# A change to a kernel

A Trainium2 kernel in raw Bass. Each change is traced through the code before it is run; then its result is given, and at the end why.

## The inputs

From the reference program:

~~~python
D_MODEL = 1024
BATCH = 1
SEQ = 256
DEPTH = 2
GRID_W = 64
CTX_LEN = 256
EPS = 1e-6
NEG_INF = -1e30
D_A = 1024
K_A = 3
N_HEADS = 8
N_KV = 2
HEAD_DIM = 128
GROUP = N_HEADS // N_KV
Q_W = N_HEADS * HEAD_DIM
KV_W = N_KV * HEAD_DIM
WINDOW = 128
BLOCK = 128
ROPE_THETA = 10000.0
D_C = 1024
K_C = 4
LRU_BLOCKS = 8
LRU_BS = D_C // LRU_BLOCKS
LRU_C = 8.0
D_D = 1024
K_D = 31
N_BRANCH = 4
D_FF = -(-8 * D_MODEL // (3 * 256)) * 256
SPLIT_SIZES = (D_A, D_A, D_A, Q_W, KV_W, KV_W, D_C, D_C, D_D, D_D, N_BRANCH * D_MODEL)
N_IN = 3 * D_A + Q_W + 2 * KV_W + 2 * D_C + 2 * D_D + N_BRANCH * D_MODEL
kernel_name = 'hybrid_parallel_dit_block'
_drawn_inputs = setup_inputs
def setup_inputs(seed: int = 0) -> dict:
    key = jax.random.key(seed)
    ks = iter(jax.random.split(key, 40))
    f32 = jnp.float32
    def nrm(shape, scale):
        return jax.random.normal(next(ks), shape, f32) * scale
    u = jax.random.uniform(next(ks), (DEPTH, 2, D_C), f32, 0.9, 0.999)
    s = u ** (1.0 / LRU_C)
    lam = jnp.log(s) - jnp.log1p(-s)
    return {
        'x': nrm((BATCH, SEQ, D_MODEL), 1.0),
        'c': nrm((BATCH, D_MODEL), 1.0),
        'ctx': nrm((BATCH, CTX_LEN, D_MODEL), 1.0),
        'c_ctx': nrm((D_MODEL,), 1.0),
        'w_mod': nrm((DEPTH, D_MODEL, 6 * D_MODEL), 0.5 * D_MODEL ** -0.5),
        'b_mod': nrm((DEPTH, 6 * D_MODEL), 0.02),
        'g_mix': 1.0 + nrm((DEPTH, D_MODEL), 0.02),
        'w_in': nrm((DEPTH, D_MODEL, N_IN), D_MODEL ** -0.5),
        'conv_a': nrm((DEPTH, K_A, D_A), K_A ** -0.5),
        'sink': nrm((DEPTH, N_HEADS), 0.5),
        'conv_c': nrm((DEPTH, K_C, D_C), K_C ** -0.5),
        'conv_c_b': nrm((DEPTH, D_C), 0.02),
        'lru_wa': nrm((DEPTH, 2, LRU_BLOCKS, LRU_BS, LRU_BS), LRU_BS ** -0.5),
        'lru_ba': nrm((DEPTH, 2, D_C), 0.02),
        'lru_wx': nrm((DEPTH, 2, LRU_BLOCKS, LRU_BS, LRU_BS), LRU_BS ** -0.5),
        'lru_bx': nrm((DEPTH, 2, D_C), 0.02),
        'lru_lam': lam,
        'conv_d': nrm((DEPTH, K_D, D_D), K_D ** -0.5),
        'conv_d_b': nrm((DEPTH, D_D), 0.02),
        'ln_d_g': 1.0 + nrm((DEPTH, D_D), 0.02),
        'ln_d_b': nrm((DEPTH, D_D), 0.02),
        'w_a_out': nrm((DEPTH, D_A, D_MODEL), D_A ** -0.5),
        'w_b_out': nrm((DEPTH, Q_W, D_MODEL), Q_W ** -0.5),
        'w_c_out': nrm((DEPTH, D_C, D_MODEL), D_C ** -0.5),
        'w_d_out': nrm((DEPTH, D_D, D_MODEL), D_D ** -0.5),
        'w_out': nrm((DEPTH, D_MODEL, D_MODEL), D_MODEL ** -0.5),
        'g_ffn': 1.0 + nrm((DEPTH, D_MODEL), 0.02),
        'w_ffn_in': nrm((DEPTH, D_MODEL, 2 * D_FF), D_MODEL ** -0.5),
        'w_ffn_out': nrm((DEPTH, D_FF, D_MODEL), D_FF ** -0.5),
        'g_final': 1.0 + nrm((D_MODEL,), 0.02),
    }
def setup_inputs(seed=0):
    import zlib
    import numpy as np
    out = dict(_drawn_inputs(seed))
    spreads = {}
    factors = {'g_mix': 3.714,
     'sink': 8.0,
     'lru_ba': 48.656,
     'lru_bx': 37.798,
     'conv_d_b': 38.489,
     'ln_d_g': 64.0,
     'ln_d_b': 64.0,
     'g_ffn': 7.502,
     'g_final': 8.419,
     'conv_c_b': 3.563}
    for name, (base, spread) in spreads.items():
        noise = np.random.default_rng([zlib.crc32(name.encode()), seed]).standard_normal(out[name].shape)
        drawn = base * np.exp(spread * noise) if base else spread * noise
        out[name] = jnp.asarray(drawn.astype(out[name].dtype))
    for name, factor in factors.items():
        out[name] = (out[name] * factor).astype(out[name].dtype)
    return out
~~~

## The kernel

This version passes the check below. Parts that the changes do not touch are left out, as marked.

~~~python
from contextlib import ExitStack
import numpy as np
import concourse.bass as bass
from concourse import mybir
P = 128
F32 = mybir.dt.float32
F32R = mybir.dt.float32r
ALU = mybir.AluOpType
ACT = mybir.ActivationFunctionType
AX = mybir.AxisListType
ds = bass.ds
DEPTH = 2
# ... lines 13 to 15 left out
NC = 256
NT = NX + NC
# ... lines 18 to 20 left out
TAPS_A, TAPS_C, TAPS_D = 3, 4, 31
# ... lines 22 to 63 left out
LAYER_SLABS = sum(n for _, n in STAGES)
# ... lines 65 to 74 left out
ATTENTION = [[("t0", 8), ("t1", 10), ("o0", 11), ("t2", 13), ("o1", 14), ("o2", 16)],
             [("t0", 12), ("t1", 14), ("o0", 16), ("o1", 16)]]
class Steps:
    def __init__(self, sem, names, base=0):
        self.sem = sem
        self.names = names.split()
        self.base = base
    def at(self, n, name):
        return n * len(self.names) + (self.base + self.names.index(name) + 1)
def build(nc, stream, modw, lruw, xT, cT, prm, rope, consts, outT):
    with ExitStack() as ctx:
# ... lines 86 to 94 left out
        S = sb("S", KC * NT)
        G = sb("G", KC * GW)
        CD = sb("CD", KC * NT)
        PADA = sb("PADA", 2 * GW)
# ... lines 99 to 112 left out
        LT = sb("LT", 5 * 16)
# ... lines 114 to 116 left out
        SM = sb("SM", 3 * 14)
        PS = ctx.enter_context(nc.psum_tensor("PS", [P, 8, 512], F32))
# ... lines 119 to 128 left out
        PR = [tmp(4), PADA[:, 0:NT]]
# ... lines 130 to 150 left out
        def bank(b, w=NT, a=0):
# ... lines 152 to 162 left out
        hi_done = [sem(f"hi_done{s}") for s in range(2)]
        lo_done = [[sem(f"lo_done{h}_{s}") for s in range(2)] for h in range(2)]
        tile_done = [sem(f"tile_done{s}") for s in range(2)]
        slab_out = [sem(f"slab_out{s}") for s in range(2)]
        mod_loaded = [sem(f"mod_loaded{s}") for s in range(2)]
        mod_used = [sem(f"mod_used{s}") for s in range(2)]
        mod_copied = sem("mod_copied")
        mod_cols = sem("mod_cols")
        in_loaded, par_loaded, lru_loaded = sem("in_loaded"), sem("par_loaded"), sem("lru_loaded")
        x_loaded, rope_loaded = [sem(f"x_loaded{j}") for j in range(2)], sem("rope_loaded")
        first_loaded = [sem(f"first_loaded{j}") for j in range(MOD_FIRST // 2)]
        table_set = sem("table_set")
        out_stored = sem("out_stored")
        eps_set, sigmoid_c, silu_c, sel_sum = sem("eps_set"), sem("sigmoid_c"), sem("silu_c"), sem("sel_sum")
        def stage_sems(l):
            a = {}
            def st(name, names=""):
                a[name] = Steps(sem(f"{name}_{l}"), names)
            def both(name, names, turns):
                a[name] = Steps(sem(name), names) if l == 0 else Steps(L[0][name].sem, names, turns * len(names.split()))
            st("lam_a", "abs exp")
            st("lam_v", "pos den inv z z2 p6 p5 p4 p3 p2 p1 p0 log sp c0 c1 hb")
            first = " ".join(f"m0_{p} m1_{p} a0_{p} a1_{p}" for p in range(KC // 2)) + " pad" if l == 0 else "m0 m1 a0 a1"
            st("mod_v", f"b2 {first} m2 m3 m4 m5 a2 a3")
            for nm in ("n1", "n2"):
                for eng in "apvhs":
                    st(f"{nm}_{eng}")
            st("cf_a", "ru sq th")
            st("cf_v", "u0 u1 u2 u3 p")
            st("ci_a", "r0 r1 i0 i1 t0 t1 a0 a1")
            st("ci_s", "s0 s1")
            st("ci_v", "iu0 iu1 w0 w1")
            st("ci_r", "b0 b1 h0 h1 rec y")
            st("ci_h", "zh")
            st("ci_l", "zl")
            st("ci_p", "gates")
            st("ac_a", "c" if l else "c zh")
            st("ac_v", "c0 c1 c2" if l else "g c0 c1 c2")
            st("cd")
            both("bz_h", "z", KC)
            both("bz_l", "z", KC)
            st("ab_a", "z0 z1")
            st("ab_v", "p0 l0 l1" if l else "e0 e1 p0 p1 l0")
            for nm in ("co", "ao", "do"):
                both(f"{nm}_a", "sg", KC)
            st("bo_a", "sg")
            both("ao_v", "t", KC)
            both("do_v", "t", KC)
            st("bo_v", "s")
            st("kv_a", "c0 v0 x0 x1")
            st("kv_v", "a0 a1 b0 s0 b1 s1")
            st("kv_p", "r0 r1")
            st("q_a", "c0 c1 x0 x1" if l == 0 else "c0 c1")
            st("q_v", "a0 b0 s0 b1 s1")
            st("q_p", "r0 r1")
# ... lines 218 to 225 stand in the diff
            st("ln_v", " ".join(["mu"] + [f"c{k}" for k in tiles] + ["rstd", "n0"]
                                + [f"n{k} s{k - 1}" for k in tiles if k > 0] + [f"s{KC - 1}"]))
            st("ln_a", " ".join([f"q{k}" for k in tiles] + ["rms"] + [f"g{k}" for k in tiles]))
            st("ln_p", "mean var")
            st("ln_h")
            st("ln_l")
            st("pad_v")
            st("ws_a")
            st("ws_v")
            for nm in ("wo", "fo"):
                st(f"{nm}_v", "x0")
            for f in range(len(FF_PARTS)):
                both(f"fi{f}_a", "sg zh", FF_PARTS[f])
                both(f"fi{f}_v", "p z", FF_PARTS[f])
            return a
        L = []
        for l in range(DEPTH):
            L.append(stage_sems(l))
        fin_a, fin_p, fin_v, fin_s = sem("fin_a"), sem("fin_p"), sem("fin_v"), sem("fin_s")
        block = ctx.enter_context(nc.Block())
        def all_out(e, l, stage):
            for s in range(2):
                e.wait_ge(slab_out[s], pair_base(l, stage) + 1)
        def read(e, l, stage):
            for s in range(2):
                e.wait_ge(tile_done[s], 2 * pair_base(l, stage))
        def out_of(e, l, stage, n):
            e.wait_ge(slab_out[n % 2], pair_base(l, stage) + n // 2 + 2)
        def residual_of(name):
            return "wo" if name == "w_out" else "fo"
        def seqs_of(l):
            return 2 if l == 0 else 1
        @block.sync
        def _(sp):
            def load(n, s):
                sp.dma_start(RAW[:, s * SLAB:(s + 1) * SLAB], slab_of(stream, n)).then_inc(raw_loaded[s], 16)
            def load_mod(n, s):
                sp.dma_start(CD[:, s * SLAB:(s + 1) * SLAB], slab_of(modw, n)).then_inc(mod_loaded[s], 16)
            def slab_of(t, n):
                return t[n] if isinstance(n, int) else t[ds(n, 1)]
            sp.dma_start(CIN[:, :], cT).then_inc(in_loaded, 16)
            sp.dma_start(CST[:, :], consts).then_inc(par_loaded, 16)
            sp.dma_start(PRM[:, :], prm).then_inc(par_loaded, 16)
            for j in range(2):
                part = slice(j * KC // 2 * NT, (j + 1) * KC // 2 * NT)
                sp.dma_start(X[:, part], xT[:, part]).then_inc(x_loaded[j], 16)
            load(0, 0)
            for j, n in enumerate(MOD_ORDER):
                sp.dma_start(MOD_HOMES[j], slab_of(modw, n)).then_inc(first_loaded[j // 2], 16)
            sp.wait_ge(mod_used[0], 2)
            load(1, 1)
            sp.dma_start(ROPE[:, :], rope).then_inc(rope_loaded, 16)
            for l in range(DEPTH):
                for s in range(2):
                    sp.wait_ge(mod_used[s], MOD_FIRST // 2 if l == 0 else (l + 1) * NMOD // 2)
# ... lines 281 to 314 left out
        def _(pool):
# ... lines 316 to 337 left out
        def _(pe):
# ... lines 339 to 446 left out
            def keep_warm(count):
                for _ in range(count):
# ... lines 449 to 494 left out
            for l in range(DEPTH):
# ... lines 496 to 538 left out
                units = 3 if l == 0 else 2
                dv, da, dp = a["di_v"], a["di_a"], a["di_p"]
                def scores(n, u, kv, s):
# ... lines 542 to 545 left out
                    else:
                        for q in range(2):
                            last = mm(bank(6, NC, q * NC), QS[s][2 + q],
                                      KT[kv][:, NX:NT], True, True)
                    last.then_inc(a["di_s"].sem, 1)
                def turn(n, u):
                    pe.wait_ge(dv.sem, dv.at(n, f"q{u}"))
                    for q in range(4):
                        last = nc.tensor.transpose(bank(4 + u, P, q * P), PR[u % 2][:, q * P:(q + 1) * P], IDENT)
                    last.then_inc(dp.sem, 1)
                def weigh(n, u, kv):
                    pe.wait_ge(da.sem, da.at(n, f"t{u}"))
                    if u < 2:
                        for q in range(4):
                            last = mm(bank(7, P, u * P), VT[kv][q], PT[u][:, q * P:(q + 1) * P], q == 0, q == 3)
                    else:
                        for q in range(2):
                            for r in range(2):
                                last = mm(bank(7, P, NX + q * P), VT[kv][2 + r],
                                          PT[0][:, (2 * q + r) * P:(2 * q + r + 1) * P], r == 0, r == 1)
                    last.then_inc(dp.sem, 1)
                b = pair_base(l, "q")
                slab(b, 0, [(H, W), (H, W)], halves=1)
                for n in range(1, 4):
                    slab(b + n // 2, n % 2, [(H, W), (H, W)], halves=1)
                    if n == 1:
                        pe.wait_ge(a["kv_v"].sem, a["kv_v"].at(0, "s1"))
                    if n == 3:
                        for u in range(2):
                            scores(0, u, 0, 0)
                        pe.wait_ge(a["q_v"].sem, a["q_v"].at(0, "s1"))
                    rotate(a["q_a"], a["q_p"], n - 1, (n - 1) % 2)
                pe.wait_ge(a["q_v"].sem, a["q_v"].at(1, "s1"))
                rotate(a["q_a"], a["q_p"], 3, 1)
                b = pair_base(l, "d_in")
                for n in range(HEADS):
                    kv, s = n // (HEADS // KVH), n % 2
                    parts = list(ATTENTION[l])
                    if n == 0:
                        parts = [("s2", 4)] + parts if units == 3 else parts
                    else:
                        for u in range(units):
                            scores(n, u, kv, s)
                    begin(b + n // 2, s, 1)
                    done = 0
                    for x, steps in parts + [("", 2 * KC)]:
                        for done in range(done, steps):
                            t, k = divmod(done, KC)
                            if done == KC // 2:
                                second_half(b + n // 2, s)
                            last = products(s, t, H, W, k)
                            if k == KC - 1:
                                last.then_inc(tile_done[s], 1)
                        done = steps
                        if x and x[0] == "s":
                            pe.wait_ge(a["q_v"].sem, a["q_v"].at(2, "s1"))
                            scores(n, 2, kv, s)
                        elif x:
                            turn(n, int(x[1])) if x[0] == "t" else weigh(n, int(x[1]), kv)
                stage(l, "c_out", [(H, W), (Z, W)], before=lambda k: pe.wait_ge(a["ci_l"].sem, k + 1), pairs=(0, 3))
                b = pair_base(l, "c_out") + 3
                for s in range(2):
                    slab(b, s, [(H, W), (Z, W)], order=(1, 0) if s else (0, 1), halves=1)
                stage(l, "b_out", [(H, W), (Z, W)], before=lambda k: pe.wait_ge(a["bz_l"].sem, a["bz_l"].at(k, "z")))
                stage(l, "a_cu", [(H, W), (H, W)])
                stage(l, "a_b", [(H, W), (H, W)])
                lv, la, lp = a["ln_v"], a["ln_a"], a["ln_p"]
                stage(l, "a_out", [(H, W), (Z, W)], before=lambda k: pe.wait_ge(a["ab_v"].sem, a["ab_v"].at(k // 2, f"l{k % 2}")) if l else out_of(pe, l, "a_b", k // 2),
                      pairs=(0, 1))
                cd = a["cd"]
                pe.wait_ge(cd.sem, KC * TAPS_D)
                for k in range(KC):
                    last = mm(bank(4, W), ONES, row(CD, k, W), k == 0, k == KC - 1)
                last.then_inc(lp.sem, 1)
                stage(l, "a_out", [(H, W), (Z, W)], pairs=(1, 2))
                pe.wait_ge(la.sem, la.at(0, f"q{KC - 1}"))
                for k in range(KC):
                    last = mm(seqs(bank(5, W), seqs_of(l)), ONES, padded(k, seqs_of(l)), k == 0, k == KC - 1)
                last.then_inc(lp.sem, 1)
                stage(l, "a_out", [(H, W), (Z, W)], pairs=(2, 3))
                b = pair_base(l, "a_out") + 3
                for s in range(2):
                    slab(b, s, [(H, W), (Z, W)], order=(1, 0) if s else (0, 1), halves=1)
                stage(l, "d_out", [(H, W), (Z, W)], before=lambda k: pe.wait_ge(a["ln_l"].sem, k + 1), pairs=(0, 3))
                b = pair_base(l, "d_out") + 3
                use = MOD_IN[0, "d_out"][1] - 2 * MOD_IN[0, "d_out"][2] + 6
                for s in range(2):
                    slab(b, s, [(H, W), (Z, W)], mods=[(r, use + s) for r in range(2)] if l == 0 else [],
                         order=(1, 0) if s else (0, 1), halves=1)
                stage_and_sums(l, "w_out", KC, lambda k: pe.wait_ge(a["ws_v"].sem, k + 1), l, "n2", W, W)
                pe.wait_ge(a["mod_v"].sem, a["mod_v"].at(0, "m5"))
                mod_base[0] = 2 * NMOD * 2
                for f, nf in enumerate(FF_PARTS):
                    stage(l, f"ff_in{f}", [(H, W), (H, W)], ready=(a["n2_h"].sem, seqs_of(l)) if f == 0 else None)
                    if f < len(FF_PARTS) - 1:
                        stage(l, f"ff_out{f}", [(Z, W), (Z, W)], nf, before=lambda k, f=f: out_of(pe, l, f"ff_in{f}", k))
                    else:
                        stage_and_sums(l, f"ff_out{f}", nf, lambda k, f=f: out_of(pe, l, f"ff_in{f}", k), l + 1, "n1", W, W)
        @block.scalar
        def _(act):
            def fn(out, in_, f, **kw):
                return nc.scalar.activation(out, in_, f, **kw)
            def high(m, s):
                act.wait_ge(raw_loaded[s], 16 * m + 16)
                for h in range(2):
                    x = slice(s * SLAB + h * HALF, s * SLAB + (h + 1) * HALF)
                    fn(WH[:, x], RAW[:, x], ACT.Copy).then_inc(hi_done[s], 1)
            def tiles(m, s, t=1):
                act.wait_ge(tile_done[s], 2 * m + (t + 1))
            warmed = [0]
            def table(f):
                if warmed[0]:
                    act.wait_ge(table_set, warmed[0])
                fn(WARM[:, :], EPSC, f).then_inc(table_set, 1)
                warmed[0] += 1
            def mod_copy(q, u):
# ... lines 662 to 751 left out
            norm_root(0, "n1", 2)
            for p in range(MOD_FIRST // 2):
                mod_copy(p, p)
                norm_high(0, "n1", 0, 2, range(2 * p, 2 * p + 2))
            for l in range(DEPTH):
                a = L[l]
                C = seqs_of(l)
                W = C * NX
                if l > 0:
                    norm_root(l, "n1", 2)
                    high(pair_base(l, "c_in"), 1)
                    norm_high(l, "n1", 0, 2)
# ... lines 764 to 836 left out
                def q_in(n, s, m):
# ... lines 838 to 840 left out
                    if l == 0:
                        for t in range(2):
                            fn(row(CD, 2 * n + t, NC, NX), bank(2 * s + t, NC, NX), ACT.Copy).then_inc(qs, 1)
# ... lines 844 to 846 left out
                dv, da, dp = a["di_v"], a["di_a"], a["di_p"]
                units = 3 if l == 0 else 2
                def stage_q(n, s):
                    fn(row(S, 2 + s, W), row(CD, n, W), ACT.Copy).then_inc(a["di_qs"].sem, 1)
                for n in range(4):
# ... lines 852 to 857 left out
                    if n == 2:
                        act.wait_ge(a["q_v"].sem, a["q_v"].at(0, "s0"))
                        stage_q(0, 0)
                        table(ACT.Exp)
                def probs(n, u):
                    sm = 14 * u
                    act.wait_ge(dv.sem, dv.at(n, f"n{u}"))
                    if u < 2:
                        fn(PR[u], bank(4 + u), ACT.Exp, scale=SCALE, bias=SM[:, sm + 4:sm + 5],
                           accum_out=SM[:, sm + 6:sm + 7]).then_inc(da.sem, 1)
                    else:
                        for q in range(2):
                            fn(PR[0][:, q * NC:(q + 1) * NC], bank(6, NC, q * NC), ACT.Exp, scale=SCALE,
                               bias=SM[:, sm + 4 + q:sm + 5 + q], accum_out=SM[:, sm + 6 + q:sm + 7 + q]).then_inc(da.sem, 1)
                    act.wait_ge(dv.sem, dv.at(n, f"f{u}"))
                    q = 2 if u == 2 else 1
                    fn(SM[:, sm + 8:sm + 8 + q], SM[:, sm + 8:sm + 8 + q], ACT.Exp).then_inc(da.sem, 1)
# ... lines 875 to 877 left out
                def d_in(n, s, m, more=True):
                    def turned(u):
                        act.wait_ge(dp.sem, dp.at(n, f"t{u}"))
                        if u == 2:
                            act.wait_ge(dp.sem, dp.at(n, "o0"))
                        fn(PT[u % 2], bank(4 + u), ACT.Copy).then_inc(da.sem, 1)
# ... lines 884 to 888 left out
                    turned(0)
                    if units == 3:
                        probs(n, 2)
                    turned(1)
                    if units == 3:
                        turned(2)
# ... lines 895 to 897 left out
                    act.wait_ge(dp.sem, dp.at(n, f"o{units - 1}"))
                    act.wait_ge(a["di_qs"].sem, n + 1)
                    fn(row(CD, n, W), bank(7, W), ACT.Copy).then_inc(da.sem, 1)
                    tiles(m, s)
                    fn(padded(n, C), seqs(bank(2 * s + 1, W), C), ACT.Tanh, scale=0.5).then_inc(da.sem, 1)
# ... lines 903 to 905 left out
                act.wait_ge(a["q_v"].sem, a["q_v"].at(2, "s1"))
# ... lines 907 to 915 left out
                act.wait_ge(da.sem, da.at(KC - 1, "zh"))
# ... lines 917 to 991 left out
                stage_and_squares(l, "w_out", l, "n2", W)
                norm_root(l, "n2", C)
                high(pair_base(l, "ff_in0"), 1)
                table(ACT.Sigmoid)
                norm_high(l, "n2", 24, C)
                for f in range(len(FF_PARTS)):
# ... lines 998 to 1005 left out
                    else:
                        if l + 1 < DEPTH:
                            decay(l + 1)
                        stage_and_squares(l, f"ff_out{f}", l + 1, "n1", W)
# ... lines 1010 to 1012 left out
        def _(dve):
            V = nc.vector
            def tt(out, x, y, op):
                return V.tensor_tensor(out, x, y, op)
            def stt(out, x, sc, y, op0, op1):
                return V.scalar_tensor_tensor(out, x, sc, y, op0, op1)
            def ts(out, x, s1, s2, op0, op1=None):
                return V.tensor_scalar(out, x, s1, s2, op0, op1) if op1 is not None else V.tensor_scalar(out, x, s1, None, op0)
            MUL, ADD, SUB, MAX = ALU.mult, ALU.add, ALU.subtract, ALU.max
# ... lines 1022 to 1035 left out
            def low(m, s):
                dve.wait_ge(hi_done[s], 2 * m + 2)
                x = slice(s * SLAB + HALF, (s + 1) * SLAB)
                tt(WL[:, x], RAW[:, x], WH[:, x].bitcast(F32), SUB).then_inc(lo_done[1][s], 1)
            def z_low(n, w, src):
                return tt(row(ZL, n, w), src, row(ZH, n, w).bitcast(F32), SUB)
            def inverse(done, chunks):
                V.reciprocal(tmp(0, chunks, 2 * chunks), tmp(0, 0, chunks)).then_inc(done, 1)
                dve.wait_ge(done, 1)
                for c in range(chunks):
                    ts(tmp(1, c * P, (c + 1) * P), IDENT, tmp(0, chunks + c, chunks + c + 1), None, MUL).then_inc(done, 1)
            def decay_rates(l):
                la, lv = L[l]["lam_a"], L[l]["lam_v"]
                k0, y, pos, z, z2 = (LT[:, 0:16], LT[:, 16:32], LT[:, 32:48], LT[:, 48:64], LT[:, 64:80])
                dve.wait_ge(la.sem, 2)
                ts(pos, par(l, "lam", 0, 16), -1.0, 0.0, MUL, MAX).then_inc(lv.sem, 1)
                ts(k0, y, 2.0, None, ADD).then_inc(lv.sem, 1)
                dve.wait_ge(lv.sem, lv.at(0, "den"))
                V.reciprocal(z, k0).then_inc(lv.sem, 1)
                dve.wait_ge(lv.sem, lv.at(0, "inv"))
                tt(z, z, y, MUL).then_inc(lv.sem, 1)
                dve.wait_ge(lv.sem, lv.at(0, "z"))
                tt(z2, z, z, MUL).then_inc(lv.sem, 1)
                dve.wait_ge(lv.sem, lv.at(0, "z2"))
                ts(k0, z2, 1.0 / 15, None, MUL).then_inc(lv.sem, 1)
                for j in range(6, 0, -1):
                    dve.wait_ge(lv.sem, lv.at(0, f"p{j}"))
                    stt(k0, k0, 1.0 / (2 * j + 1), z2, ADD, MUL).then_inc(lv.sem, 1)
                dve.wait_ge(lv.sem, lv.at(0, "p0"))
                stt(k0, k0, 1.0, z, ADD, MUL).then_inc(lv.sem, 1)
                dve.wait_ge(lv.sem, lv.at(0, "log"))
                stt(k0, k0, 2.0, pos, MUL, ADD).then_inc(lv.sem, 1)
                dve.wait_ge(lv.sem, lv.at(0, "sp"))
                for j, f in enumerate((-4.0, 2.0)):
                    ts(LC[:, 16 * j:16 * j + 16], k0, f, None, MUL).then_inc(lv.sem, 1)
                ts(HB, par(l, "ba", 0, 32), 0.5, None, MUL).then_inc(lv.sem, 1)
                dve.wait_ge(lv.sem, lv.at(0, "hb"))
            V.memset(EPSC, EPS).then_inc(eps_set, 1)
            V.memset(EPS4, 4 * EPS).then_inc(eps_set, 1)
            V.memset(SILC[:, :], 0.0).then_inc(eps_set, 1)
            dve.wait_ge(eps_set, 3)
            dve.wait_ge(sigmoid_c, 1)
            tt(SILC[:, 30:30 + 32 * KC].rearrange("p (k c) -> p k c", c=32)[:, :, 0:2], CIN[:, :].rearrange("p (k c) -> p k c", c=2),
               SG[:, :].rearrange("p (k c) -> p k c", c=2), MUL).then_inc(silu_c, 1)
            dve.wait_ge(par_loaded, 32)
            for g in range(1, 4):
                if g > 1:
                    dve.wait_ge(sel_sum, g - 1)
                tt(SELB[:, :], SELB[:, :] if g > 1 else IDENT[:, 0:2 * MOD_BATCH], IDENT[:, 32 * g:32 * g + 2 * MOD_BATCH], ADD)\
                    .then_inc(*((silu_c, 1) if g == 3 else (sel_sum, 1)))
            for l in range(DEPTH):
                a = L[l]
                C = seqs_of(l)
                W = C * NX
                mv = a["mod_v"]
                def modulation(lo, hi, cols, names, which, g, off):
                    dve.wait_ge(mod_cols, cols)
                    for c in range(2):
                        tt(MOD[:, c * 48 + lo:c * 48 + hi], PS[:, 4, 0:96].rearrange("p (n c) -> p c n", c=2)[:, c, lo:hi],
                           par(l, "b_mod", lo, hi - lo), ADD).then_inc(mv.sem, 1)
                    dve.wait_ge(mv.sem, mv.at(0, names[0]))
                    for c in range(2 if names[1] else 0):
                        stt(AMP[:, (2 * which + c) * KC:(2 * which + c + 1) * KC],
                            MOD[:, c * 48 + off:c * 48 + off + KC], 1.0, par(l, g, 0, KC), ADD, MUL).then_inc(mv.sem, 1)
                    if names[1]:
                        dve.wait_ge(mv.sem, mv.at(0, names[1]))
                ts(BD2[:, :], par(l, "conv_d_b", 0, KC), 2.0, None, MUL).then_inc(mv.sem, 1)
# ... lines 1103 to 1106 left out
                if l == 0:
# ... lines 1108 to 1110 left out
                    for k in range(1, KC):
# ... lines 1112 to 1114 left out
                        tt(tmp(1), tmp(1), SQUARES[k % 2], ADD).then_inc(sums, 1)
                    rows = G[:, :].rearrange("p (k n) -> p k n", n=GW)
                    V.memset(rows[:, KC - 1:KC, PAD + NX:PAD + NX + 2 * PAD], 0.0).then_inc(slab_out[0], 1)
                    V.memset(rows[:, KC - 1:KC, GW - PAD:GW], 0.0).then_inc(slab_out[1], 1)
                    inverse_root("n1", 2)
                    nv, na, nh = a["n1_v"].sem, a["n1_a"].sem, a["n1_h"].sem
                    for p in range(KC // 2):
                        dve.wait_ge(mod_cols, p + 1)
                        for c in range(2):
                            tt(MOD[:, c * 48:c * 48 + 16].rearrange("p (h n) -> p h n", h=2)[:, :, 2 * p:2 * p + 2],
                               PS[:, 4, 0:32].rearrange("p (h n c) -> p c h n", h=2, c=2)[:, c, :, 2 * p:2 * p + 2],
                               par(l, "b_mod", 0, 16).rearrange("p (h n) -> p h n", h=2)[:, :, 2 * p:2 * p + 2], ADD).then_inc(mv.sem, 1)
                        dve.wait_ge(mv.sem, mv.at(0, f"m1_{p}"))
                        for c in range(2):
                            stt(AMP[:, c * KC + 2 * p:c * KC + 2 * p + 2], MOD[:, c * 48 + 8 + 2 * p:c * 48 + 10 + 2 * p], 1.0,
                                par(l, "g_mix", 2 * p, 2), ADD, MUL).then_inc(mv.sem, 1)
# ... lines 1131 to 1135 left out
                        for k in range(2 * p, 2 * p + 2):
                            for c in range(2):
                                dve.wait_ge(na, KC + 1 + 2 * k + c + 1)
                                stt(row(HL, k, NX, c * NX), row(S, k, NX, c * NX), MOD[:, c * 48 + k:c * 48 + k + 1],
                                    row(HH, k, NX, c * NX).bitcast(F32), ADD, SUB).then_inc(nh, 1)
                    V.memset(rows[:, :, 0:PAD], 0.0)
                    V.memset(rows[:, 0:KC - 1, PAD + NX:PAD + NX + 2 * PAD], 0.0)
                    V.memset(rows[:, 0:KC - 1, GW - PAD:GW], 0.0).then_inc(mv.sem, 1)
                    dve.wait_ge(mv.sem, mv.at(0, "pad"))
                    decay_rates(0)
                else:
                    modulation(0, 16, mod_batch(DEPTH * NMOD - 1)[0] + 1, ("m1", "a1"), 0, "g_mix", 8)
# ... lines 1148 to 1150 left out
                def norm(nm, which, shift, c_all):
# ... lines 1152 to 1159 left out
                    def lows(k):
                        for c in range(c_all):
                            dve.wait_ge(na, KC + 1 + k * c_all + c + 1)
                            stt(row(HL, k, NX, c * NX), bank(2 + 2 * (k % 2) + c, NX),
                                MOD[:, c * 48 + shift + k:c * 48 + shift + k + 1],
                                row(HH, k, NX, c * NX).bitcast(F32), ADD, SUB).then_inc(nh, 1)
# ... lines 1166 to 1170 left out
                if l > 0:
                    inverse_root("n1", 2)
                    norm("n1", 0, 0, 2)
                def conv(out, src_at, n, c, name, taps, step, first_bias=None, some=None):
                    o = seqs(out, c)
                    for k in some or range(taps):
                        src, w = src_at(k - taps // 2), par(l, name, n + 8 * k)
                        if k == 0 and first_bias is not None:
                            ins = ts(o, src, w, first_bias, MUL, ADD)
                        elif k == 0:
                            ins = ts(o, src, w, None, MUL)
                        else:
                            ins = stt(o, src, w, o, MUL, ADD)
                        step(k, ins)
# ... lines 1185 to 1187 left out
                def lows(n):
                    s, m = n % 2, b + n // 2
                    for h in range(2):
                        dve.wait_ge(hi_done[s], 2 * m + (h + 1))
                        x = slice(s * SLAB + h * HALF, s * SLAB + (h + 1) * HALF)
                        tt(WL[:, x], RAW[:, x], WH[:, x].bitcast(F32), SUB).then_inc(lo_done[h][s], 1)
                def front(n):
# ... lines 1195 to 1199 left out
                    def tap(k, ins):
                        ins.then_inc(fv.sem, 1)
# ... lines 1202 to 1206 left out
                    stt(padded(n, C), seqs(tmp(4, 0, W), C), 1.0 / GELU_A, seqs(bank(2 * s + 1, W), C), ADD, MUL).then_inc(fv.sem, 1)
                def gelu(n):
                    s = n % 2
                    dve.wait_ge(fa.sem, fa.at(n, "th"))
                    stt(padded(n, C), seqs(tmp(4, 0, W), C), 1.0, seqs(bank(2 * s + 1, W), C), ADD, MUL).then_inc(slab_out[s], 1)
                def weights(n):
                    for d in range(2):
                        dve.wait_ge(aa.sem, aa.at(n, f"i{d}"))
                        u, i = tmp(n % 2), lru(n, 2 * d + 1)
                        stt(seqs(i, 2), seqs(i, 2), 1.0, seqs(u, 2) if d else ctx_first(u), ADD, MUL).then_inc(av.sem, 1)
                def sums(n):
                    for d in range(2):
# ... lines 1219 to 1221 left out
                        stt(x, lru(n, 6 + d), 1.0, x, ADD, MUL).then_inc(av.sem, 1)
                def driven(n, d):
                    return bank(4 + d) if n == KC - 1 else lru(n, 2 * d + 1)
                def scans(n):
                    for d in range(2):
                        dve.wait_ge(a["ci_s"].sem, a["ci_s"].at(n, f"s{d}"))
                        dve.wait_ge(av.sem, av.at(n, f"w{d}"))
                        tt(driven(n, d), lru(n, 2 * d + 1), lru(n, 2 * d), MUL).then_inc(ar.sem, 1)
                    for d in range(2):
# ... lines 1231 to 1234 left out
                        V.tensor_tensor_scan(h, c, x, 0.0, MUL, ADD).then_inc(ar.sem, 1)
                def outputs(n):
                    dve.wait_ge(ar.sem, ar.at(n, "h1"))
                    tt(seqs(lru(n, 0, W), C), ctx_first(lru(n, 4))[:, 0:C], seqs(lru(n, 5, W), C), ADD).then_inc(ar.sem, 1)
# ... lines 1239 to 1263 left out
                def gated(which, first=False, at=0):
                    def body(n, s, m):
                        sa = a[which + "_a"]
                        dve.wait_ge(sa.sem, sa.at(n, "sg"))
                        if first:
                            tt(row(S, n, W), tmp(at + s, 0, W), bank(2 * s + 1, W), MUL).then_inc(slab_out[s], 1)
                        else:
                            sv = a[which + "_v"]
                            dve.wait_ge(slab_out[1 - s], m + (1 + s))
                            tt(bank(7, W), tmp(s, 0, W), bank(2 * s + 1, W), MUL).then_inc(sv.sem, 1)
                            dve.wait_ge(sv.sem, sv.at(n, "t"))
                            tt(row(S, n, W), row(S, n, W), bank(7, W), ADD).then_inc(slab_out[s], 1)
                    return body
                def cosines(sa, sv, n, s, out):
                    for t in range(2):
                        dve.wait_ge(sa.sem, sa.at(n, f"x{t}" if "x0" in sa.names else f"c{t}"))
                        tt(out(t), bank(2 * s + t, NX), COS, MUL).then_inc(*((slab_out[s], 1) if t else (sv.sem, 1)))
                def turned(sv, sp_, n, s, out):
                    dve.wait_ge(sp_.sem, sp_.at(n, "r1"))
                    for t in range(2):
                        turn = bank(6 + s, NX, t * NX)
                        tt(turn, turn, SIN, MUL).then_inc(sv.sem, 1)
                        dve.wait_ge(sv.sem, sv.at(n, f"b{t}"))
                        tt(out(t), out(t), turn, ADD).then_inc(sv.sem, 1)
                b = pair_base(l, "kv")
                kv = a["kv_v"]
                dve.wait_ge(rope_loaded, 16)
                dve.wait_ge(av.sem, av.at(KC - 1, "iu1"))
                for t in range(2):
                    if t == 0:
                        dve.wait_ge(a["kv_a"].sem, a["kv_a"].at(0, "c0"))
                    else:
                        out_of(dve, l, "kv", 0)
                    tt(KT[t][:, 0:NX], KR[t][:, 0:NX], COS, MUL).then_inc(kv.sem, 1)
                turned(kv, a["kv_p"], 0, 0, lambda t: KT[t][:, 0:NX])
                def query(n, t):
                    return row(CD, 2 * n + t, NX)
                b = pair_base(l, "c_in")
                for n in range(3):
                    dve.wait_ge(tile_done[n % 2], 2 * (pair_base(l, "q") + n // 2) + 2)
                    cosines(a["q_a"], a["q_v"], n, n % 2, lambda t: query(n, t))
                    if n == 0:
                        scans(KC - 1)
                        outputs(KC - 1)
                        z_out(KC - 1)
                    if n < 2:
                        turned(a["q_v"], a["q_p"], n, n % 2, lambda t: query(n, t))
                dv, da = a["di_v"], a["di_a"]
                units = 3 if l == 0 else 2
                def scalars(u):
                    q = 2 if u == 2 else 1
                    return (SM[:, 14 * u + 2 * j:14 * u + 2 * j + q] for j in range(7))
                def maxima(n, u):
                    sink = par(l, "sink", n)
                    def step(ins, name):
                        ins.then_inc(dv.sem, 1)
                        dve.wait_ge(dv.sem, dv.at(n, name))
                    mx, mm_, nm, _, es, _, _ = scalars(u)
                    dve.wait_ge(a["di_s"].sem, a["di_s"].at(n, f"s{u}"))
                    if u < 2:
                        far = bank(4 + u, P, (1 - u) * P)
                        step(tt(far, far, TRI[u], ADD), f"k{u}")
                        step(V.reduce_max(mx, bank(4 + u), AX.X), f"m{u}")
                    else:
                        step(V.reduce_max(mx, seqs(bank(6), 2), AX.X), "m2")
# ... lines 1329 to 1358 stand in the diff
                b = pair_base(l, "d_in")
                for n in range(KC):
                    d_in_slab(n, n % 2, n // 2 + b)
                def conv_d(taps):
                    sv = a["cd"].sem
                    for i, k in taps:
                        for t in range(2):
                            j = 2 * i + t
                            acc = seqs(bank(4 + i % 2, W, t * W) if l else bank(4 + 2 * (i % 2) + t, W), C)
                            w = par(l, "conv_d", j + 8 * k)
                            out = seqs(row(CD, j, W), C) if k == TAPS_D - 1 else acc
                            if k > 0:
                                dve.wait_ge(sv, 2 * conv_order().index((i, k - 1)) + t + 1)
                            if k == 0:
                                ins = ts(out, padded(j, C, -(TAPS_D // 2)), w, BD2[:, j:j + 1], MUL, ADD)
                            else:
                                ins = stt(out, padded(j, C, k - TAPS_D // 2), w, acc, MUL, ADD)
                            ins.then_inc(sv, 1)
                all_out(dve, l, "c_out")
                b = pair_base(l, "c_out")
                for n in range(KC):
                    s, m = n % 2, b + n // 2
                    conv_d(conv_taps("c_out", n))
                    if n == KC - 1:
                        for k in range(KC):
                            dve.wait_ge(a["bz_h"].sem, a["bz_h"].at(k, "z"))
                            z_low(k, W, row(CD, k, W)).then_inc(a["bz_l"].sem, 1)
                    dve.wait_ge(tile_done[s], 2 * m + 2)
                    gated("co", first=True)(n, s, m)
                dve.wait_ge(a["bz_l"].sem, a["bz_l"].at(KC - 1, "z"))
                all_out(dve, l, "b_out")
                b = pair_base(l, "b_out")
                for n in range(KC):
                    s, m, taps = n % 2, b + n // 2, conv_taps("b_out", n)
                    conv_d(taps[:-1])
                    dve.wait_ge(tile_done[s], 2 * m + 2)
                    dve.wait_ge(a["bo_a"].sem, n + 1)
                    part = bank(7, W) if l else tmp(2 + s, 0, W)
                    if n > 0:
                        dve.wait_ge(a["bo_v"].sem, n)
                    tt(part, tmp(s, 0, W), bank(2 * s + 1, W), MUL).then_inc(slab_out[s], 1)
                    conv_d(taps[-1:])
                    dve.wait_ge(slab_out[s], m + 2)
                    tt(row(S, n, W), row(S, n, W), part, ADD).then_inc(a["bo_v"].sem, 1)
                V.memset(PADA[:, :], 0.0).then_inc(a["pad_v"].sem, 1)
                dve.wait_ge(a["pad_v"].sem, 1)
                b = pair_base(l, "a_cu")
                for n in range(KC):
                    s, m = n % 2, b + n // 2
                    sa, sv, taps = a["ac_a"], a["ac_v"], conv_taps("a_cu", n)
                    seq = PADA[:, s * GW:(s + 1) * GW].rearrange("p (c t) -> p c t", c=2)
                    conv_d(taps[0:1])
                    dve.wait_ge(tile_done[s], 2 * m + 2)
                    dve.wait_ge(sa.sem, sa.at(n, "c"))
                    tt(seq[:, 0:C, PAD:PAD + NX], seqs(tmp(s, 0, W), C), seqs(bank(2 * s + 1, W), C), MUL)\
                        .then_inc(*((slab_out[s], 1) if l else (sv.sem, 1)))
                    conv_d(taps[1:2])
                    for k in range(TAPS_A):
# ... lines 1417 to 1424 left out
                        (stt(o, src, w, acc, MUL, ADD) if k else ts(o, src, w, None, MUL)).then_inc(sv.sem, 1)
# ... lines 1426 to 1432 left out
                for n in range(KC // 2):
# ... lines 1434 to 1437 left out
                    if l:
# ... lines 1439 to 1441 left out
                        for t in range(2):
                            tt(bank(6 + t, W), bank(2 * s + t, W), row(S, 2 * n + t, W, NX), MUL)\
                                .then_inc(*((slab_out[s], 1) if t else (sv.sem, 1)))
                    else:
                        for t in range(2):
                            tt(tmp(2 * s + t, 0, W), row(ZH, 2 * n + t, W).bitcast(F32), row(ZL, 2 * n + t, W).bitcast(F32), ADD)\
                                .then_inc(sv.sem, 1)
                        for t in range(2):
                            dve.wait_ge(sv.sem, sv.at(n, f"e{t}"))
                            tt(tmp(2 * s + t, 0, W), bank(2 * s + t, W), tmp(2 * s + t, 0, W), MUL).then_inc(sv.sem, 1)
# ... lines 1452 to 1460 left out
                ts(bank(4, W), bank(4, W), 1.0 / D, None, MUL).then_inc(lv.sem, 1)
                dve.wait_ge(lv.sem, lv.at(0, "mu"))
                for k in range(KC):
                    tt(row(CD, k, W), row(CD, k, W), bank(4, W), SUB).then_inc(lv.sem, 1)
                stage(l, "a_out", gated("ao"), some=(1, 2))
                dve.wait_ge(la.sem, la.at(0, "rms"))
                V.reciprocal(bank(4, W), tmp(5, 0, W)).then_inc(lv.sem, 1)
                dve.wait_ge(lv.sem, lv.at(0, "rstd"))
                def ln_gate(k):
                    dve.wait_ge(la.sem, la.at(0, f"g{k}"))
                    stt(row(CD, k, W), row(CD, k, W), par(l, "ln_b", k), bank(5 + k % 2, W), ADD, MUL)\
# ... lines 1472 to 1507 left out
                def residual(n, s, gt, t):
                    ins = []
                    for c in range(C):
# ... lines 1511 to 1513 left out
                        ins.append(stt(x, bank(2 * s + t, NX, c * NX), g, x, MUL, ADD))
                    return ins
# ... lines 1516 to 1518 left out
                def added_and_summed(name, gt, after, nm):
# ... lines 1520 to 1522 left out
                    for n in range(KC // 2):
                        s, m = n % 2, b + n // 2
                        for k in range(max(1, 2 * n - 2), 2 * n):
# ... lines 1526 to 1528 left out
                            tt(row(S, 0, W) if k == KC - 3 else bank(7, W), bank(7, W), row(S, k, W), ADD).then_inc(part, 1)
# ... lines 1530 to 1535 left out
                added_and_summed("w_out", 16, l, "n2")
                if l == 0:
                    modulation(32, 48, mod_batch(NMOD - 1)[0] + 1, ("m5", "a3"), 1, "g_ffn", 32)
                inverse_root("n2", C)
                norm("n2", 1, 24, C)
                for f in range(len(FF_PARTS)):
                    fa, fv = a[f"fi{f}_a"], a[f"fi{f}_v"]
                    def ff_in(n, s, m):
                        dve.wait_ge(fa.sem, fa.at(n, "sg"))
                        tt(tmp(2 + s, 0, W), tmp(s, 0, W), bank(2 * s, W), MUL).then_inc(fv.sem, 1)
                        dve.wait_ge(fv.sem, fv.at(n, "p"))
                        dve.wait_ge(slab_out[1 - s], m + (1 + s))
                        tt(bank(7, W), tmp(2 + s, 0, W), bank(2 * s + 1, W), MUL).then_inc(fv.sem, 1)
# ... lines 1549 to 1556 left out
                    else:
                        added_and_summed(f"ff_out{f}", 40, l + 1, "n1")
# ... lines 1559 to 1566 left out
def slab_tiles(w, c0, c1=None, r0=0):
    cols = [c0, c0 + P if c1 is None else c1]
    rows = min(w.shape[0] - r0, D)
    out = np.zeros((P, KC, 2, P), np.float32)
    for t, c in enumerate(cols):
        out[:, :rows // P, t, :] = w[r0:r0 + rows, c:c + P].reshape(rows // P, P, P).transpose(1, 0, 2)
    return out.reshape(P, SLAB)
def layer_stream(w_in, w_a, w_b, w_c, w_d, w_out, w_fi, w_fo):
    at = dict(zip(("a_b", "a_c", "a_u", "q", "k", "v", "r_g", "r_u", "d_v", "d_g", "gl"),
                  np.cumsum([0, D, D, D, D, 256, 256, D, D, D, D])))
# ... lines 1577 to 1654 left out
~~~

## The check

Each version is built for the chip and then run in the instruction-level simulator with its race detector on. The run must end, and the outputs must be finite and agree with the reference within bounds. A version can fail by a data race, a semaphore race, a deadlock, NaN or inf, wrong values, a read of memory that it has not written, or a refusal by the build. The simulator fills memory that was never written with NaN and refuses most reads of bytes that still belong to an earlier tile. The race detector takes semaphore waits and drains, with what follows from them, as order. Queue order serves between TensorE's matmuls and transposes, except in the row-tile case below; on another engine it does not order a compute instruction's write after an earlier compute instruction's read, whatever the distance. It also counts as data races, when nothing orders them, two engines on one PSUM bank and 32-partition quadrant, reads included; two matmuls from different row tiles of one tiling mode into one bank and quadrant; and two Pool instructions in which different Q7 cores both read or both write the same 16 partitions, the cores being counted from each operand's start partition. A wait on an engine's compute instruction covers its earlier compute instructions. Most reads of SBUF or PSUM bytes last written under another tensor's name are refused, padding included.

## Change 1, to the kernel above

~~~diff
--- before.py
+++ after.py
@@ -218,8 +218,7 @@
             ctx_unit = l == 0
             st("di_qs")
             st("di_a", "p0 e0 p1 e1 t0 " + ("p2a p2 e2 " if ctx_unit else "") + "t1 " + ("t2 " if ctx_unit else "") + "zh th")
-            st("di_v", "k0 m0 s0 n0 f0 k1 m1 s1 n1 f1 " + ("m2 s2 n2 f2 " if ctx_unit else "") + "d0 r0 q0 d1 r1 q1 "
-               + ("d2 r2 q2a q2 " if ctx_unit else ""))
+            st("di_v", "k0 m0 s0 n0 f0 k1 m1 s1 n1 f1 d0 r0 q0 d1 r1 q1 " + ("m2 s2 n2 f2 d2 r2 q2a q2" if ctx_unit else ""))
             st("di_s", " ".join(f"s{u}" for u in range(2 + ctx_unit)))
             st("di_p", " ".join(x for x, _ in ATTENTION[l] if x[0] in "to"))
             tiles = range(KC)
@@ -1329,30 +1328,37 @@
                     step(ts(mm_, mx, SCALE, sink, MUL, MAX), f"s{u}")
                     ts(nm, mm_, -1.0, None, MUL).then_inc(dv.sem, 1)
                     ts(es, mm_, -1.0, sink, MUL, ADD).then_inc(dv.sem, 1)
+                def normalised(n, u):
+                    def step(ins, name):
+                        ins.then_inc(dv.sem, 1)
+                        dve.wait_ge(dv.sem, dv.at(n, name))
+                    _, _, _, dn, es, d2, rd = scalars(u)
+                    dve.wait_ge(da.sem, da.at(n, f"e{u}"))
+                    step(tt(d2, dn, es, ADD), f"d{u}")
+                    step(V.reciprocal(rd, d2), f"r{u}")
+                    if u < 2:
+                        ts(PR[u], PR[u], rd, None, MUL).then_inc(dv.sem, 1)
+                    else:
+                        for j in range(2):
+                            h = PR[0][:, j * NC:(j + 1) * NC]
+                            ts(h, h, SM[:, 14 * u + 12 + j:14 * u + 13 + j], None, MUL).then_inc(dv.sem, 1)
                 for u in range(2):
                     maxima(0, u)
+                for u in range(2):
+                    normalised(0, u)
+                turned(a["q_v"], a["q_p"], 2, 0, lambda t: query(2, t))
                 dve.wait_ge(tile_done[1], 2 * (pair_base(l, "q") + 1) + 2)
-                turned(a["q_v"], a["q_p"], 2, 0, lambda t: query(2, t))
                 cosines(a["q_a"], a["q_v"], 3, 1, lambda t: query(3, t))
                 turned(a["q_v"], a["q_p"], 3, 1, lambda t: query(3, t))
                 def d_in_slab(n, s, m):
-                    def step(ins, name):
-                        ins.then_inc(dv.sem, 1)
-                        dve.wait_ge(dv.sem, dv.at(n, name))
-                    for u in range(units):
-                        if n > 0 or u == 2:
+                    if n > 0:
+                        for u in range(2):
                             maxima(n, u)
-                    for u in range(units):
-                        _, _, _, dn, es, d2, rd = scalars(u)
-                        dve.wait_ge(da.sem, da.at(n, f"e{u}"))
-                        step(tt(d2, dn, es, ADD), f"d{u}")
-                        step(V.reciprocal(rd, d2), f"r{u}")
-                        if u < 2:
-                            ts(PR[u], PR[u], rd, None, MUL).then_inc(dv.sem, 1)
-                        else:
-                            for j in range(2):
-                                h = PR[0][:, j * NC:(j + 1) * NC]
-                                ts(h, h, SM[:, 14 * u + 12 + j:14 * u + 13 + j], None, MUL).then_inc(dv.sem, 1)
+                        for u in range(2):
+                            normalised(n, u)
+                    if units == 3:
+                        maxima(n, 2)
+                        normalised(n, 2)
                     dve.wait_ge(tile_done[s], 2 * m + 2)
                     dve.wait_ge(da.sem, da.at(n, "th"))
                     stt(padded(n, C), padded(n, C), 1.0, seqs(bank(2 * s, W), C), ADD, MUL).then_inc(slab_out[s], 1)
~~~

### Trace

1. The hunks in order.
 - Hunk 1 reorders the names of `di_v`. The group `m2 s2 n2 f2` moves behind `q1`. The set of names is the same.
 - Hunk 2a adds `normalised(n, u)`, which touches SM columns, PR[0], PR[1], `da` and `dv`.
 - Hunk 2b calls `normalised(0, 0)` and `normalised(0, 1)` before `turned(... 2 ...)`. That turn uses PSUM bank 6 and the semaphore `q_v`.
 - Hunk 2c moves the wait on `tile_done[1]` behind that turn.
 - Hunk 2d rewrites `d_in_slab`. For n > 0 it does maxima 0 and 1, then normalised 0 and 1. With three units, maxima 2 and normalised 2 follow.

2. Does the count in `di_v` match the increments? For l = 0 a head has 10 names for maxima 0 and 1, then 6 for d, r and q, then 4 (m2 s2 n2 f2), then 4 (d2 r2 q2a q2), which makes 24. The code for n = 0 issues 5 + 5 + 3 + 3 + 4 + 4 = 24 in that order. In n = 3 the base is 72, `q0` is 72 + 13 = 85, and the thirteenth increment of that head is `ts(PR[0], ...)`. For l = 1 the count is 16 and the order is unchanged. In `maxima`, u = 2 has no `k2`, which agrees with the names. All increments come from Vector in queue order, so the values mean what their names say.

3. Can the new head order starve the context unit? For n = 0 the Tensor queue issues `scores(0, 2)` at ("s2", 4), after `q_v.at(2, "s1")`. `turn(0, 0)` at step 8 waits for `q0`. Vector issues q0 and q1 first, then the query turns, then `maxima(0, 2)`, which waits for `s2`. Tensor issues s2 without needing anything of unit 2. On Scalar the printed order in `d_in` is `turned(0)`, `probs(n, 2)`, `turned(1)`. `turned(0)` needs dp `t0`, hence q0, which no longer sits behind unit 2. For n = 4 all three scores precede the slab, and the chain is the same. The printed lines hold no cycle here.

4. Is PR[0] overwritten by unit 2 too early? `probs(n, 2)` writes PR[0] after `turned(0)`, which has waited for `dp.at(n, "t0")`, the transpose that read PR[0]. `normalised(n, 2)` waits for `e2`. Tensor's `turn(n, 2)` waits for `q2`. Those lines close the question.

5. Are the reads in `normalised` written first? `dn` is the `accum_out` of `probs`, and `es` is rewritten by the Exp that raises `e{u}`. Waiting for `e{u}` covers both, as a wait covers the engine's earlier instructions. `d2` and `rd` are each followed by a wait in `step` before the next read. The Trainium skill's Vector page says queue order alone does not make such a read safe, and here the waits are kept.

6. Can Vector now stand waiting for `e0` while Scalar waits for Vector? `turned(... 2 ...)` supplies `q_v.at(2, "s1")`, and Scalar has `act.wait_ge(a["q_v"].sem, a["q_v"].at(2, "s1"))` after the definition of `d_in`. If `probs(0, 0)` were issued behind that wait, Vector would stand at `e0` with s1 of slab 2 still to come, and both would stop. The calls of `probs` for u < 2 are in left-out lines (875 to 877, 884 to 888 or 907 to 915). `table(ACT.Exp)` inside the query loop at n == 2 fits an early call, but it does not prove one. This remains open as a possible hang.

7. The moved `tile_done[1]` wait: `turned(2)` waits for `sp_.at(2, "r1")` and touches bank 6 and `query(2, t)`, not the accumulation banks of slab 3. `cosines(3)` reads `bank(2 * s + t)` with s = 1, banks 2 and 3, and comes after the wait. This move is sound.

8. What order did the old position of the normalising code give to the query turns? `turned(q_v, q_p, 3, 1, ...)` uses `turn = bank(6 + s, NX, t * NX)` with s = 1, so bank 7, columns 0 to 511. It multiplies the bank by SIN in place, then reads it in `tt(out(t), out(t), turn, ADD)`. `weigh(0, 0)` on Tensor writes `bank(7, P, u * P)`, columns 0 to 127 of the same bank, on all partitions. What puts that write after Vector's reads?

9. The Tensor waits between `rotate(a["q_a"], a["q_p"], 3, 1)` and `weigh(0, 0)` are these.
 - For l = 0, `q_v.at(2, "s1")`, value 15, which is before slab 3's increments 16 to 20.
 - `turn(0, 0)` waits for `q0`, and `turn(0, 1)` waits for `q1`.
 - `weigh` waits for `da.at(0, "t0")`.
 - `begin(b, 0, 1)` and `second_half(b, 0)` are left out. They are called with s = 0, while slab 3 of the query has s = 1, and `cosines(3)` raises `slab_out[1]`.

10. Before the change `q0` of head 0 was raised in `d_in_slab(0, ...)`, after `turned(3)` on Vector. A wait for q0 therefore covered the bank 7 reads. Now q0 (value 13) and q1 (16) are raised ahead of `turned(2)`, `cosines(3)` and `turned(3)`. Neither reaches forward to them.

11. Could t0 carry the order? Scalar raises t0 after `dp.at(0, "t0")` and its own earlier work. Its latest printed wait on `q_v` names slab 2, value 15. `probs(0, 2)`, whose `n2` does follow `turned(3)`, comes after `turned(0)` on Scalar. In l = 0 `("o0", 11)` stands before `("t2", 13)`, so unit 2's chain comes too late. In l = 1 there is no unit 2 at all, nor the wait at s2. No printed line in either layer ties `q_v.at(3, "s1")` to the Tensor queue before `weigh(0, 0)`.

12. Is the missing order counted even if timing separates the accesses? Vector reads and writes bank 7 while Tensor may write it. The Trainium skill's PSUM page says two engines on the same bank and quadrant at once raise a collision, and that the hardware does not arbitrate. The detector asks for a wait, and none is shown. Wrong values of the rotated query would be a further effect.

13. Bank 6 meets the same question: `scores(0, 2)` writes it, and `turned(2)` uses it. The line `pe.wait_ge(a["q_v"].sem, a["q_v"].at(2, "s1"))` in the "s" branch still covers that one. Only bank 7 lost its cover.

14. Weighing: the strongest finding is the bank 7 conflict between `turned(3)` on Vector and `weigh(0, 0)` on Tensor, in both layers, on the printed waits. The hang of step 6 would come earlier, but it depends on an unseen placement of `probs(0, u)`. The forecast is a data race on PSUM bank 7, with the hang second.

Verdict before the run: it fails with a data race (chance of passing: 12 in 100).

### Result

The version failed with a data race.

~~~text
PsumBankConflict: PSUM bank conflict (core 0): PE WRITE(PS) and the earlier DVE READ(PS) both use PSUM bank 7, partitions 0-31, and nothing orders them: the earlier instruction is DVE instruction #288 and engine PE is only synchronized with DVE instructions through #282.
Prior Instruction I-14511 : DVE TensorTensor wait:S[q_v_0]>=19 out=[dt.float32@CD_set+3584:[[4096, 128], [1, 256]]] in=[dt.float32@CD_set+3584:[[4096, 128], [1, 256]], dt.float32@PS_set+3840:[[4096, 128], [1, 256]]] op=AluOpType.add  update:S[q_v_0]++1
Current Instruction I-1715 :  PE Matmult wait:S[di_a_0]>=5 out=[dt.float32@PS_set+3584:[[4096, 128], [1, 128]]] in=[dt.float32@TMP_set+2560:[[3584, 128], [1, 128]], dt.float32@S_set+2048:[[4096, 128], [1, 128]]] start_tensor_calc=True stop_tensor_calc=False tile_size=(128, 128) tile_position=(0, 0) 
~~~

## Trying a fix

Steps 8 to 11 found it. DVE #288, the add waiting for q_v 19, is slab 3's s1; six instructions earlier, #282 is slab 2's s1, value 15. PE's di_a wait of 5 is t0, so I-1715 is weigh(0, 0), which needs q_v value 20 first.

~~~diff
--- before.py
+++ after.py
@@ -554,4 +554,6 @@
                     last.then_inc(dp.sem, 1)
                 def weigh(n, u, kv):
+                    if n == 0 and u == 0:
+                        pe.wait_ge(a["q_v"].sem, a["q_v"].at(3, "s1"))
                     pe.wait_ge(da.sem, da.at(n, f"t{u}"))
                     if u < 2:
~~~

The wait stands before the first attention write to bank 7 in each layer, and Tensor queue order carries it to later ones. Every count stays. turned(3) needs only rotate(3) and the query work ahead of it, and the old q0 already waited for it, so no new cycle shows. The early normalising stays. What remains is a second fault in left-out Scalar lines or in layer 1. Chance of passing: 88 in 100.

The patched version passed the check.

The run confirms that the wait orders bank 7 and stops nothing in either layer; the patched version was not run on a chip. It cures the fault and keeps the early normalising, giving up an overlap of `weigh(0, 0)`, and of the work behind it in the Tensor queue, with the turn of slab 3. "`turned(3)` needs only rotate(3) and the query work ahead of it" is false: on Vector it also stands behind `normalised(0, u)`, which waits for `e{u}`.

## Why change 1 failed

The deciding rule is bank × quadrant, in the check and in the Trainium skill's PSUM page: two engines conflict there even on disjoint columns. Before the change `q0` of head 0 was raised behind the turn of slab 3, so the wait for it in `turn(0, 0)` ordered bank 7 as well.

A run on a chip can go wrong too. The PSUM page says that simultaneous access raises `PSUM_COLLISION` and gives wrong reads. Whether the two overlap on a chip was not tried.

The trace in hindsight. The forecast was right, by the true cause. Steps 8 to 11 decided it, and they hold. Step 6 rested on left-out lines for the calls of `probs(0, u)`, and step 9 on the unprinted `begin` and `second_half`. The patched version keeps the same Vector order and adds one Tensor wait, so the hang of step 6 is not there. The message agrees that the unseen lines of step 9 bring no order. Layer 1, named in step 14, was not reported; the message shows layer 0. The patched version has the wait in both layers.

To carry over. When work that raises a semaphore moves earlier on an engine, list every other engine's waits on it and check which earlier accesses they covered besides the named result, PSUM banks by bank and quadrant.
